# A change to a kernel

A Trainium2 kernel in raw Bass. Each change is traced through the code before it is run; then its result is given, and at the end why.

## The inputs

From the reference program:

~~~python
D_MODEL = 1024
BATCH = 1
SEQ = 512
DEPTH = 2
N_MIXERS = 2
HEAD_DIM = 64
N_HEADS = D_MODEL // HEAD_DIM
N_KV_HEADS = N_HEADS // 4
GROUP = N_HEADS // N_KV_HEADS
Q_DIM = N_HEADS * HEAD_DIM
KV_DIM = N_KV_HEADS * HEAD_DIM
QKV_DIM = Q_DIM + 2 * KV_DIM
WINDOW = 128
BLOCK = 128
ROT_DIM = HEAD_DIM // 4
ROPE_THETA = 500000.0
CONV_CH = D_MODEL
CONV_WIDTH = 31
D_FF = 2816
FFN_RES_WEIGHT = 0.5
NORM_EPS = 1e-6
LN_EPS = 1e-5
N_ATTN_LAYERS = (DEPTH + 1) // 2
N_CONV_LAYERS = DEPTH // 2
kernel_name = "hybrid_swa_sink_conformer_conv_macaron"
_drawn_inputs = setup_inputs
def setup_inputs(seed: int = 0) -> dict:
    key = jax.random.key(seed)
    ks = jax.random.split(key, 20)
    def nrm(k, shape, scale):
        return jax.random.normal(k, shape, jnp.float32) * scale
    na, nc = N_ATTN_LAYERS, N_CONV_LAYERS
    return {
        "x": nrm(ks[0], (BATCH, SEQ, D_MODEL), 1.0),
        "norm_pre": 1.0 + nrm(ks[1], (DEPTH, 3, D_MODEL), 0.05),
        "norm_post": 1.0 + nrm(ks[2], (DEPTH, 3, D_MODEL), 0.05),
        "w_ffn_in": nrm(ks[3], (DEPTH, 2, D_MODEL, 2 * D_FF), D_MODEL ** -0.5),
        "w_ffn_out": nrm(ks[4], (DEPTH, 2, D_FF, D_MODEL), D_FF ** -0.5),
        "attn_w_qkv": nrm(ks[5], (na, D_MODEL, QKV_DIM), D_MODEL ** -0.5),
        "attn_b_qkv": nrm(ks[6], (na, QKV_DIM), 0.02),
        "attn_w_o": nrm(ks[7], (na, Q_DIM, D_MODEL), Q_DIM ** -0.5),
        "attn_b_o": nrm(ks[8], (na, D_MODEL), 0.02),
        "attn_sinks": nrm(ks[9], (na, N_HEADS), 0.5),
        "conv_w_pw1": nrm(ks[10], (nc, D_MODEL, 2 * CONV_CH), D_MODEL ** -0.5),
        "conv_b_pw1": nrm(ks[11], (nc, 2 * CONV_CH), 0.02),
        "conv_w_dw": nrm(ks[12], (nc, CONV_WIDTH, CONV_CH), CONV_WIDTH ** -0.5),
        "conv_b_dw": nrm(ks[13], (nc, CONV_CH), 0.02),
        "conv_ln_g": 1.0 + nrm(ks[14], (nc, CONV_CH), 0.05),
        "conv_ln_b": nrm(ks[15], (nc, CONV_CH), 0.02),
        "conv_w_pw2": nrm(ks[16], (nc, CONV_CH, D_MODEL), CONV_CH ** -0.5),
        "conv_b_pw2": nrm(ks[17], (nc, D_MODEL), 0.02),
    }
def setup_inputs(seed=0):
    import zlib
    import numpy as np
    out = dict(_drawn_inputs(seed))
    spreads = {}
    factors = {'attn_sinks': 3.917, 'conv_b_pw1': 4.851, 'conv_ln_b': 5.182, 'conv_b_pw2': 3.273}
    for name, (base, spread) in spreads.items():
        noise = np.random.default_rng([zlib.crc32(name.encode()), seed]).standard_normal(out[name].shape)
        drawn = base * np.exp(spread * noise) if base else spread * noise
        out[name] = __import__('jax').numpy.asarray(drawn.astype(out[name].dtype))
    for name, factor in factors.items():
        out[name] = (out[name] * factor).astype(out[name].dtype)
    return out
~~~

## The kernel

This version passes the check below. Parts that the changes do not touch are left out, as marked.

~~~python
from contextlib import ExitStack
import numpy as np
import concourse.bass as bass
from concourse import mybir
F32 = mybir.dt.float32
F32R = mybir.dt.float32r
BF16 = mybir.dt.bfloat16
ALU = mybir.AluOpType
ACT = mybir.ActivationFunctionType
AX = mybir.AxisListType
P = 128
D = 1024
T = 512
# ... lines 14 to 109 left out
def build_program(nc, stream, xT, cols_in, rope_c, rope_s, ident_in, ident_b_in, mask_in, taps_in, conv_in,
                  u_dram, z_dram, outT):
    ctx = ExitStack()
    with ctx:
# ... lines 114 to 136 left out
        ident_b, mask = sb("ident_b", [P, P], BF16), sb("mask", [P, 2, 2 * P], BF16)
# ... lines 138 to 192 left out
        bank = [two_banks[i // 2][:, i % 2, :] for i in range(8)]
# ... lines 194 to 230 left out
        s_dve = sem("vector_chain")
# ... lines 232 to 234 left out
        s_qk, s_m, s_exp, s_p = sem("scores_ready"), sem("max_ready"), sem("exp_done"), sem("probs_ready")
# ... lines 236 to 310 left out
        def _(sp):
# ... lines 312 to 340 left out
                sp.dma_start(taps[b], taps_in[i, :, :]).then_inc(s_taps[b], 16)
            def store_u(i):
                sp.wait_ge(s_u, i + 1)
                sp.dma_start(u_dram[i, :, :], u[i % 2]).then_inc(s_ud[i % 2], 16)
            def load_groups(i):
                sp.wait_ge(s_ud[i % 2], 16 * (i // 2 + 1))
                if i >= UGS:
                    sp.wait_ge(s_cv, PAIRS * (i - UGS + 1))
                sp.dma_start(ug[:, i % UGS, :, PAD:], by_groups(u_dram, i)).then_inc(s_ug[i], 16)
            def store_z(i):
                sp.wait_ge(s_zc, i + 1)
                sp.dma_start(by_groups(z_dram, i), zg[i]).then_inc(s_zd[i % 4], 16)
            def load_y(i):
                sp.wait_ge(s_zd[i % 4], 16 * (i // 4 + 1))
                sp.dma_start(y[:, i, :], z_dram[i, :, :]).then_inc(s_y[i], 16)
            conv_at = PLAIN_AT[PW1] + 2 * RING
            loads(2 * RING, conv_at)
            for j in range(KD):
                at = conv_at + 2 * j
                load(at)
                if j < KD - 1:
                    load(at + 1)
                if j == 0:
                    sp.wait_ge(s_root, 3 * 4 + 1)
                    for i in range(len(taps)):
                        load_taps(i)
                if j == KD - 2:
                    for i in range(EARLY):
                        store_z(i)
                if j == KD - 1:
                    store_z(EARLY)
                    store_z(EARLY + 1)
                store_u(j)
                load_groups(j)
                if 2 <= j < KD - 1:
                    load_taps(j + 1)
            sp.wait_ge(s_ug[KD - 1], 16)
            sp.wait_ge(s_cv, PAIRS * 6)
            for i in range(EARLY + 1):
                load_y(i)
            store_z(5)
            load(at + 1)
            load_y(4)
            load_y(5)
            store_z(6)
            store_z(7)
            load_y(6)
            load_y(7)
            loads(conv_at + PW1_SLOTS, SLOTS + 4 * FAST_SLOTS)
            def store(done, first, m, tok):
                sp.wait_ge(done, (SUBS - 1) * KD + m - first + 1)
                sp.dma_start(outT[m * P:(m + 1) * P, tok], h[:, m, tok]).then_inc(s_out, 16)
            for m in range(PE_FULL, KD):
                store(s_ha, PE_FULL, m, HALVES[0])
            for m in range(PE_OUT, KD):
                store(s_h, PE_OUT, m, HALVES[1])
            sp.wait_ge(s_out, 16 * (KD - PE_FULL + KD - PE_OUT + PE_OUT))
        @block.gpsimd
        def _(pool):
            pool.wait_ge(s_h0[KD - 1], 16)
            for dst, src in ((ident_b, ident_b_in), (ident, ident_in), (rc, rope_c), (rs, rope_s)):
                pool.dma_start(dst[:, :], src[:, :]).then_inc(s_const, 16)
            pool.dma_start(mask[:, :, :], mask_in[:, :, :]).then_inc(s_const, 16)
            pool.dma_start(conv_c[:, :], conv_in[:, :]).then_inc(s_const, 16)
            def swap(c, x):
                half = ROT // 2
                pool.wait_ge(s_qb, c + 1)
                for o in range(0, P, HD):
                    pool.dma_start(swapped[c][o:o + half, :], x[o + half:o + ROT, :]).then_inc(s_swap[c], 16)
                    pool.dma_start(swapped[c][o + half:o + ROT, :], x[o:o + half, :]).then_inc(s_swap[c], 16)
            pool.wait_ge(s_mm, QKV)
            nc.gpsimd.memset(a_lo[:, :, :].bitcast(F32), 0.0).then_inc(s_zeros, 1)
            pool.wait_ge(s_mm, QKV + RING)
            nc.gpsimd.memset(spare, 0.0).then_inc(s_zeros, 1)
            pool.wait_ge(s_zeros, 2)
            for c in range(10):
                swap(c, kT[:, c, :] if c < 2 else qT[:, c - 2, :])
            pool.wait_ge(s_cols, 16)
            for t in range(NB):
                if t % 2:
# ... lines 421 to 426 stand in the diff
            for i in range(UGS):
                nc.gpsimd.memset(ug[:, i, :, 0:PAD], 0.0).then_inc(s_zeros, 1)
        CONSTS = 6 * 16
        @block.tensor
        def _(pe):
            def mm3(out, lw, lx, first, last):
                nc.tensor.matmul(out, lw[0], lx[0], start=first, stop=False)
                nc.tensor.matmul(out, lw[0], lx[1], start=False, stop=False)
                return nc.tensor.matmul(out, lw[1], lx[0], start=False, stop=last)
            def x_block(s, k, last=KD - 1):
                return mm3(bank[s][:, :], (blk(w_hi, s, k), blk(w_lo, s, k)), (x_hi[:, k, :], x_lo[:, k, :]),
                           k == 0, k == last)
            def keep_warm(count, out=7):
                for _ in range(count):
                    nc.tensor.matmul(bank[out][:, :], ident_b[:, :], mask[:, :, :], start=True, stop=True)
            def add_columns(src, first, last, blocks=range(NB)):
                for t in blocks:
                    for part in range(2):
                        to = slice(part * HALF, (part + 1) * HALF)
                        ins = nc.tensor.matmul(STAT[to, t:t + 1], src[:, t * P + part * HALF:t * P + (part + 1) * HALF],
                                               ones[:, 0:1], start=(first and t == blocks[0]), stop=last,
                                               skip_group_check=True)
                return ins
            def broadcast(out=BCAST, blocks=range(NB)):
                for t in blocks:
                    ins = nc.tensor.matmul(out[:, t * P:(t + 1) * P], r_col[:, t:t + 1].broadcast_to([P, P]),
                                           ident[:, :], start=True, stop=True)
                return ins
            def first_products():
                pe.wait_ge(s_warm, 1)
                for _ in range(9):
                    nc.tensor.matmul(bank[5][:, :], warm[:, 0:P], warm[:, 0:T], start=True, stop=True)
                for k in range(KD - 2):
                    pe.wait_ge(s_xhi, k + 1)
                    pe.wait_ge(s_hi0, k + 1)
                    for s in range(RING):
                        nc.tensor.matmul(bank[FIRST_BANKS[s]][:, :], blk(w_hi, s, k), x_hi[:, k, :], start=(k == 0),
                                         stop=False)
                    pe.wait_ge(s_lo0, k + 1)
                    for s in range(RING):
                        nc.tensor.matmul(bank[FIRST_BANKS[s]][:, :], blk(w_lo, s, k), x_hi[:, k, :], start=False,
                                         stop=False)
                    pe.wait_ge(s_x, k + 1)
                    for s in range(RING):
                        nc.tensor.matmul(bank[FIRST_BANKS[s]][:, :], blk(w_hi, s, k), x_lo[:, k, :], start=False,
                                         stop=False)
                pe.wait_ge(s_lo0, KD - 1)
                pe.wait_ge(s_x, KD)
                for s in range(RING):
                    pe.wait_ge(s_lo, s + 1)
                    for k in range(KD - 2, KD):
                        last = mm3(bank[FIRST_BANKS[s]][:, :], (blk(w_hi, s, k), blk(w_lo, s, k)),
                                   (x_hi[:, k, :], x_lo[:, k, :]), False, k == KD - 1)
                    last.then_inc(s_mm, 1)
            def four_slots(n0, x, out, hi_ready, lo_ready):
                for k in range(KD - 2):
                    pe.wait_ge(*hi_ready(k))
                    for s in range(RING):
                        if k == 0:
                            pe.wait_ge(s_lo, n0 + s + 1)
                            pe.wait_ge(s_evac, n0 + s - RING + 1)
                        nc.tensor.matmul(bank[out[s]][:, :], blk(w_hi, s, k), x[0][:, k, :], start=(k == 0), stop=False)
                        nc.tensor.matmul(bank[out[s]][:, :], blk(w_lo, s, k), x[0][:, k, :], start=False, stop=False)
                    pe.wait_ge(*lo_ready(k))
                    for s in range(RING):
                        nc.tensor.matmul(bank[out[s]][:, :], blk(w_hi, s, k), x[1][:, k, :], start=False, stop=False)
                pe.wait_ge(*lo_ready(KD - 1))
                for s in range(RING):
                    for k in range(KD - 2, KD):
                        last = mm3(bank[out[s]][:, :], (blk(w_hi, s, k), blk(w_lo, s, k)),
                                   (x[0][:, k, :], x[1][:, k, :]), False, k == KD - 1)
                    last.then_inc(s_mm, 1)
            def first_four(n0, sub):
                A, B = HALVES
                w = [[(slot(part, s) if s < 2 else side(part, s - 2))[:, k * P:(k + 1) * P] for part in (w_hi, w_lo)]
                     for s in range(RING) for k in range(KD)]
                def upper(k, tok):
                    for s in range(RING):
                        if k == 0 and tok == A:
                            pe.wait_ge(s_lo, n0 + s + 1)
# ... lines 507 to 709 left out
                        pe.wait_ge(s_g1, pair)
                    if product == UP5:
                        if pair > 1:
                            pe.wait_ge(s_up1, pair - 1)
                        if i == 0:
                            pe.wait_ge(s_evac, n0)
                    if product == UP6:
                        pe.wait_ge(s_seen, 3 * pair + 1)
                    if product == UP7:
                        pe.wait_ge(s_seen, 3 * pair + 2)
                    if product == UP4:
                        pe.wait_ge(s_seen, 3 * pair + 3)
                    if product == UP3:
                        pe.wait_ge(s_up2, pair + 1)
                    for k in range(KD // 2):
                        at = slice(k * P, (k + 1) * P)
                        w = unit(w_hi, pair, product)[:, at], unit(w_lo, pair, product)[:, at]
                        x = form(0, product)[:, k, :], form(1, product)[:, k, :]
                        passes = (w[0], x[0]), (w[0], x[1]), (w[1], x[0])
                        for j, (left, right) in enumerate(passes):
                            last = nc.tensor.matmul(out, left, right, start=(product in (UP1, UP2, UP5) and k + j == 0),
                                                    stop=(k == KD // 2 - 1 and j == 2), skip_group_check=True)
                    last.then_inc(s_up, 1)
            def ffn(n0, index, sub):
                n, q = n0, KF * index
                for g, chunks in enumerate(FFN_GROUPS):
                    if g == 0:
                        first_body(n, sub)
                        bodies(n + RING, 2 * chunks - RING, done=2)
                        n += 2 * chunks
                    else:
                        products(n, index, g)
                    down(n, chunks, lambda k, q=q: (s_a, q + k + 1), g == len(FFN_GROUPS) - 1, sub)
                    n += KD
                    q += chunks
            def qkv(n0, sub):
                first_body(n0, sub)
                pe.wait_ge(s_const, CONSTS)
                for c in range(RING + 2, 10):
                    body(n0 + c, c % RING)
                for half in range(2):
                    n, s = n0 + 10 + half, 2 + half
                    pe.wait_ge(s_lo, n + 1)
                    for t in range(NB):
                        if half == 0 and t % 2 == 0:
                            pe.wait_ge(s_evac, n0 + 7 + t // 2)
                        for kk in range(4):
                            k = 4 * half + kk
                            tok = slice(t * P, (t + 1) * P)
                            w, w_rest = blk(w_hi, s, kk, 2 * P), blk(w_lo, s, kk, 2 * P)
                            passes = (x_hi[:, k, tok], w), (x_hi[:, k, tok], w_rest), (x_lo[:, k, tok], w)
                            for i, (left, right) in enumerate(passes):
                                last = nc.tensor.matmul(v_out(t), left, right, start=(t % 2 == 0 and k == 0 and i == 0),
                                                        stop=(k == KD - 1 and i == 2), skip_group_check=True)
                    last.then_inc(s_mm, 1)
                    if half == 0:
                        scores(0)
                        scores(1)
            def scores(t):
                n, cp = divmod(t, 4)
                if t < 4:
                    pe.wait_ge(s_rope, 2 + 2 * (cp + 1))
                if t == 0:
                    pe.wait_ge(s_rpre, 2)
                if t == 1:
                    pe.wait_ge(s_evac, QKV + 10)
                if t >= 2:
                    pe.wait_ge(s_exp, t - 1)
                for b in range(2):
                    nc.tensor.matmul(scored(bank[(4, 0)[t % 2] + b], n), ident_b[:, :], mask[:, :, 2 * P - keys(n):],
                                     start=True, stop=False)
                for cc in range(2):
                    for b in range(2):
                        c, half = 2 * cp + cc, slice(b * HD, (b + 1) * HD)
                        last = nc.tensor.matmul(scored(bank[(4, 0)[t % 2] + b], n)[:, cc, :],
                                                qT[half, c, n * P:(n + 1) * P],
                                                kT[half, c // GROUP, (n + 1) * P - keys(n):(n + 1) * P],
                                                start=False, stop=(cc == 1))
                last.then_inc(s_qk, 1)
            def attention():
# ... lines 790 to 795 stand in the diff
                            for rows in range(2):
                                at, c = slice(rows * HALF, (rows + 1) * HALF), 4 * kb + j
                                last = nc.tensor.transpose(bank[6 + rows][:, c * HALF:(c + 1) * HALF],
                                                           prob[t % 2][at, j, kb * P:(kb + 1) * P], ident[at, at])
                    last.then_inc(s_t, 1)
                def values(t):
                    n, cp = divmod(t, 4)
                    kc = cp // 2
                    pe.wait_ge(s_tb, t + 1)
                    if t < 2:
                        pe.wait_ge(s_evac, QKV + 10 + t + 1)
                    if cp == 0:
                        pe.wait_ge(s_v, n + 1)
                    if t >= 2:
                        pe.wait_ge(s_o, t - 1)
                    for b in range(2):
                        for kb in range(0 if n else 1, 2):
                            kv = 2 * kc + b
                            last = nc.tensor.matmul(bank[2 + t % 2][b * HD:(b + 1) * HD, 0:2 * P],
                                                    V[:, n - 1 + kb, kv * HD:(kv + 1) * HD],
                                                    probT[t % 2][:, kb, b * 2 * P:(b + 1) * 2 * P],
                                                    start=(kb == (0 if n else 1)), stop=(kb == 1))
                    last.then_inc(s_pv, 1)
                def out_product(k0, k1):
                    for k in range(k0, k1):
                        if k == 0:
                            pe.wait_ge(s_exp, steps - 1)
                        if k % 2 == 0:
                            pe.wait_ge(s_o, steps - 4 + k // 2 + 1)
                        for s in range(2):
                            if k == 0:
                                pe.wait_ge(s_lo, WO + s + 1)
                            last = mm3(bank[WO_BANKS[s]][:, :], (blk(w_hi, s, k), blk(w_lo, s, k)),
                                       (a_hi[:, k, :], a_lo[:, k, :]), k == 0, k == KD - 1)
                            if k == KD - 1:
                                last.then_inc(s_mm, 1)
                steps = 4 * NB
                for t in range(steps):
                    if t + 2 < steps:
                        scores(t + 2)
                    if t:
                        values(t - 1)
                    transposes(t)
                    if t == steps - 3:
                        out_product(0, 1)
                    if t == steps - 2:
                        out_product(1, 2)
                    if t == steps - 1:
                        out_product(2, 4)
                values(steps - 1)
                out_product(4, KD)
                for m in range(2, KD - 2):
                    down_slot(WO + m, m % RING)
                last_two(WO, 1)
            def convolution(n0, sub):
                def convolve(j, halves=range(PAIRS)):
                    if 0 in halves:
                        pe.wait_ge(s_ug[j], 16)
                        if j == 0:
                            pe.wait_ge(s_zeros, 2 + UGS)
                            pe.wait_ge(s_evac, n0 + 2)
                        elif j <= EARLY:
                            pe.wait_ge(s_zg, j)
                        elif j == EARLY + 1:
                            pe.wait_ge(s_zc, EARLY + 1)
                        elif j < CONVS - 1:
                            pe.wait_ge(s_evac, n0 + PW1_SLOTS - (2 if j == EARLY + 2 else 0))
                        else:
                            pe.wait_ge(s_zc, EARLY + 2)
                    for i in halves:
                        k = PAIRS * j + i
                        pe.wait_ge(s_mat, k + 1)
                        for m in range(SHIFTS):
                            for odd, rows, out in ((0, 0, 0), (0, 1, 1), (1, 0, 1), (1, 1, 0)):
                                at, to = slice(rows * HALF, (rows + 1) * HALF), slice(out * HALF, (out + 1) * HALF)
                                block = odd * SHIFTS + m
                                last = nc.tensor.matmul(conv_out[j][to, odd, i * NT:(i + 1) * NT],
                                                        mats[k % MATS][at, block * HALF:(block + 1) * HALF],
                                                        ug[at, j % UGS, 2 * i + odd, m:m + NT],
                                                        start=(m == 0), stop=(m == PAD), skip_group_check=True)
# ... lines 876 to 948 left out
        def _(act):
# ... lines 950 to 1299 left out
        def _(dve):
# ... lines 1301 to 1653 left out
            def normalise(t):
# ... lines 1655 to 1662 left out
                ins.then_inc(s_p, 1)
# ... lines 1664 to 1871 left out
def tables():
# ... lines 1873 to 1883 left out
    mask = np.repeat(np.where(band, 0.0, -1e30).astype(np.float32)[:, None], 2, 1)
    return rc, rs, np.eye(P, dtype=np.float32), mask
# ... lines 1886 to 1904 left out
def kernel(x, norm_pre, norm_post, w_ffn_in, w_ffn_out, attn_w_qkv, attn_b_qkv, attn_w_o, attn_b_o, attn_sinks,
# ... lines 1906 to 1931 left out
    rc, rs, ident, mask = tables()
# ... lines 1933 to 1935 left out
    ins = {"stream": stream, "xT": np.ascontiguousarray(x[0].T), "cols_in": np.ascontiguousarray(col_in),
           "rope_c": rc, "rope_s": rs, "ident_in": ident, "ident_b_in": ident.astype(bf),
           "mask_in": mask.astype(bf), "taps_in": grouped_taps(w_dw.reshape(CW, D)),
# ... lines 1939 to 1946 left out
~~~

## The check

Each version is built for the chip and then run in the instruction-level simulator with its race detector on. The run must end, and the outputs must be finite and agree with the reference within bounds. A version can fail by a data race, a semaphore race, a deadlock, NaN or inf, wrong values, a read of memory that it has not written, or a refusal by the build. The simulator fills memory that was never written with NaN and refuses most reads of bytes that still belong to an earlier tile.

## Change 1, to the kernel above

~~~diff
--- before.py
+++ after.py
@@ -421,6 +421,8 @@
                     pool.wait_ge(s_evac, QKV + 11 + t // 2)
                 else:
                     pool.wait_ge(s_vs, t // 2 + 1)
+                if t == 1:
+                    pool.wait_ge(s_p, 3)
                 nc.gpsimd.tensor_tensor(V[:, t, :], V[:, t, :], cols[:, COLS["b_v"]:COLS["b_v"] + KV * HD], ALU.add
                                         ).then_inc(s_v, 1)
             pool.wait_ge(s_mm, PW1)
@@ -790,6 +792,9 @@
                 def transposes(t):
                     if t:
                         pe.wait_ge(s_tb, t)
+                    if t == 1:
+                        for _ in range(14):
+                            nc.tensor.matmul(bank[6][:, 0:T // 2], ident_b[:, :], mask[:, 0, :], start=True, stop=True)
                     pe.wait_ge(s_p, t + 1)
                     for kb in range(0 if t >= NB else 1, 2):
                         for j in range(4):
~~~

### Trace

1. The diff, in order.
 - Hunk 1, Pool queue: in the `for t in range(NB)` loop that adds `b_v` to `V[:, t, :]`, trip t = 1 gains `pool.wait_ge(s_p, 3)`. It touches `s_p`, and through the delay `s_v`, `V`, and the `ug` memsets that follow.
 - Hunk 2, TensorE queue: in `transposes(t)`, at t = 1, 14 matmuls write `bank[6][:, 0:256]` from `ident_b` and `mask[:, 0, :]`. They stand after the `s_tb` wait and before `pe.wait_ge(s_p, t + 1)`.

2. Hunk 1, values. T = 512 and the block is 128, so NB = 4 and steps = 16. `normalise(t)` ends in `ins.then_inc(s_p, 1)`, so 3 means normalise(0), (1) and (2) are done. Sixteen steps reach 3 easily. The added line is a wait only; it increments nothing and clears nothing.

3. Does normalise(2) need something Pool holds back? While Pool waits at t = 1, it has already issued the add of trip 0, so `s_v` reaches 1. All ten swaps precede the loop.
 - PE: `scores(0)` and `scores(1)` are issued in `qkv`. At attention t = 0 comes `scores(2)`, waiting for `s_exp` 1 and `s_rope` 2 + 2·3 = 8, then `transposes(0)` on `s_p` 1. At t = 1 comes `scores(3)` on `s_exp` 2, then `values(0)`, then `transposes(1)` on `s_p` 2.
 - `values(0)` has cp = 0 and waits `s_v` 1, which trip 0 gives.
 - `values(1)`, (2) and (3) have cp = 1, 2, 3 and skip the `s_v` wait.
 - `values(4)` has n = 1, cp = 0 and needs `s_v` 2. It is issued at t = 5, after `scores(7)`.
 The first printed consumer of the delayed increment therefore lies after PE has supplied scores(2) and transposes(0) and (1). The bodies of the DVE and ACT loops are left out; no printed line makes normalise(2) wait for `s_v` 2. No cycle closes here.

4. Middle and last trips: after `s_p` 3, trips t = 1, 2, 3 bring `s_v` to 2, 3, 4. `values(8)` needs 3 and `values(12)` needs 4, and neither is needed for `s_p` 3. The `ug` memsets come later; `convolve(0)` waits `s_zeros, 2 + UGS`, so delay alone cannot expose unwritten padding.

5. Does the late add race with a read of V? `values(0..3)` use kb = 1 only, hence `V[:, 0, :]`. Trip 1 writes `V[:, 1, :]`, disjoint. `values(4)` reads blocks 0 and 1 after `s_v` 2. Closed by `pe.wait_ge(s_v, n + 1)`.

6. Hunk 2, operands. `ident_b` is [128, 128] bf16; `mask[:, 0, :]` is [128, 256] bf16; the output is 256 fp32 columns, 1 KiB in one 2 KiB bank. Both operands are written by Pool DMAs counted in `s_const`, and `qkv` has `pe.wait_ge(s_const, CONSTS)` with 6·16 = 96, the full sum of six DMAs. Mask values are 0 and -1e30, finite in bf16; each output is one value plus zeros, so no inf arises.

7. Is bank 6 still being read when the matmuls start, now that they precede `s_p` 2? `transposes(0)` wrote columns c·64 for c = 4..7, i.e. 256..511 of banks 6 and 7. `pe.wait_ge(s_tb, 1)` stands ahead of the matmuls. The same count lets `values(0)`, earlier in the queue, read `probT[0][:, 1, ...]` whole, filled from both banks; so `s_tb` 1 stands for the completed evacuation of both. The `s_p` wait guards `prob`, not the bank.

8. Does the junk reach a result? `transposes(1)` to (3) write columns 256..511, untouched by 0:256; the values for n = 0 use only kb = 1. From t = 4, kb = 0 rewrites columns 0..255 before `values(4)` uses them. An older live tenant of columns 0..255 is not shown; it would have to die before `transposes(4)`. The evacuation lines are left out.

9. Accumulation bits: `start=True` clears bits over bank 6, all quadrants, but not data. No printed accumulation group is open there: values use banks 2 and 3, scores 4, 5, 0, 1. Transposes contribute no running sum.

10. Order against the following transposes: 128-row matmuls precede 64-row transposes into one bank. The Trainium skill's TensorE page says matmuls start and complete in program order; the collision warned of concerns different row tiles of one tiling mode, and the columns are disjoint. The evacuation of step 1 waits for `s_t`, incremented on the last transpose, so it follows the 14 matmuls too.

11. Weighing: hunk 1 is a delay whose wait is met before anything printed needs the delayed `s_v`; hunk 2 writes a free half bank. The riskiest access is the first matmul into bank 6, closed by `pe.wait_ge(s_tb, t)`. The residual risk is a hidden DVE or ACT dependence on `s_v` or a hidden tenant of bank 6. The forecast is a pass.

Verdict before the run: it passes the check (chance of passing: 91 in 100).

### Result

The version passed the check. It also gave the right result on a Trainium2 chip.

## Why change 1 passed

A near version failed with a data race:

~~~text
PsumBankConflict: PSUM bank conflict (core 0): PE WRITE(bank45) and the earlier DVE READ(bank45) both use PSUM bank 5, partitions 0-31, and nothing orders them: the earlier instruction is DVE instruction #454 and engine PE is only synchronized with DVE instructions through #453.
Prior Instruction I-17877 : DVE TensorReduce wait:S[exp_done]>=1 out=[dt.float32@mx_set:[[8, 128], [1, 4]]] in=[dt.float32@bank45_set:[[1024, 128], [512, 2], [128, 2], [1, 128]]] op=AluOpType.max axis=AxisListType.X  update:S[vector_chain]++1
[cut]
~~~

From that version to this one:

~~~diff
--- before.py
+++ after.py
@@ -795,5 +795,5 @@
                     if t == 1:
                         for _ in range(14):
-                            nc.tensor.matmul(bank[5][:, T // 2:T], ident_b[:, :], mask[:, 0, :], start=True, stop=True)
+                            nc.tensor.matmul(bank[6][:, 0:T // 2], ident_b[:, :], mask[:, 0, :], start=True, stop=True)
                     pe.wait_ge(s_p, t + 1)
                     for kb in range(0 if t >= NB else 1, 2):
~~~

The place most easily broken is the first of the 14 matmuls. It runs before `pe.wait_ge(s_p, t + 1)`, so whatever last read its bank must already be ordered by something else. For bank 6 that is `pe.wait_ge(s_tb, t)` with t = 1. transposes(0) filled columns 256 to 511 of banks 6 and 7, and values(0) trusts the same count to read `probT[0][:, 1, ...]`. The junk lies in columns 0 to 255, which transposes(4) rewrites before values(4) reads `kb` 0.

The near version aimed the same matmuls at `bank[5][:, T // 2:T]`. scores(2) had just filled banks 4 and 5, and the message names a DVE TensorReduce max over them, behind `exp_done` 1, which fits step 2. PE was synchronized only through DVE #453; the reduce is #454. The reduce reads columns 0 to 255 of each bank and the matmul writes 256 to 511, yet the conflict stands. The deciding rule, in the message and on the Trainium skill's PSUM page, goes by bank and partition quadrant, not by column. `s_tb` 1 does not cover that reduce. In the printed order PE next reuses banks 4 and 5 in scores(4), after `pe.wait_ge(s_exp, t - 1)` with 3.

The Pool wait for `s_p` 3 is met before values(4), the first printed need of `s_v` 2.

The trace in hindsight. The forecast was right. Step 7 decided it: it asked whether bank 6 was still being read and closed that with the `s_tb` wait ahead of the matmuls. Step 3 rightly placed the first need of `s_v` 2 at values(4).



Steps 3, 7, 8 and 10 lean on left-out lines: the DVE and ACT loops, the evacuation behind `s_tb`, older users of bank 6, and the evacuation's wait on `s_t`. The pass settles that no hidden dependence on `s_v` deadlocks this run and that no unordered reader of bank 6 was reported; the chip run also gave the right result.

To carry over. When filler matmuls are placed ahead of a wait, find the last reader on another engine of the target PSUM bank and check that a wait already passed covers it; unused columns of a bank still being read are no shelter.
